# A change to a kernel

A Trainium2 kernel in Tile. Each change is traced through the code before it is run; then its result is given, and at the end why.

## The reference

~~~python
import jax, jax.numpy as jnp
from jax import lax
import numpy as np
D_MODEL = 1024
BATCH = 1
SEQ = 2048
DEPTH = 1
DEC_BATCH = 8
DEC_SEQ = 1
PAST_LEN = 512
PAGE_SIZE = 128
D_MIX = D_MODEL
D_ATT = D_MIX // 2
D_CHK = D_MIX - D_ATT
HEAD_DIM = 64
N_HEADS = D_ATT // HEAD_DIM
CHUNK = 128
CH_GROUP = 128
N_GROUPS = D_CHK // CH_GROUP
Q_BLOCK = 128
EPS = 1e-6
SCALE = HEAD_DIM ** -0.5
SPLIT_IDX = (D_ATT, 2 * D_ATT, 3 * D_ATT, 3 * D_ATT + N_HEADS, 4 * D_ATT + N_HEADS,
             4 * D_ATT + N_HEADS + D_CHK, 4 * D_ATT + N_HEADS + 2 * D_CHK)
D_IN = 4 * D_ATT + N_HEADS + 3 * D_CHK
kernel_name = 'hymba_fox_chunk_gmlp_decode_step'
def rms_norm(x, g):
    xf = x.astype(jnp.float32)
    y = xf * lax.rsqrt(jnp.mean(xf * xf, axis=-1, keepdims=True) + EPS)
    return (y * g.astype(jnp.float32)).astype(x.dtype)
def branch_inputs(x, g_norm, w_in, b_f, g_q, g_k, g_v):
    B, S, _ = x.shape
    h = rms_norm(x, g_norm)
    p = h @ w_in
    q, k, v, fz, za, u, gv, zc = jnp.split(p, SPLIT_IDX, axis=-1)
    q = rms_norm(q.reshape(B, S, N_HEADS, HEAD_DIM), g_q)
    k = rms_norm(k.reshape(B, S, N_HEADS, HEAD_DIM), g_k)
    v = v.reshape(B, S, N_HEADS, HEAD_DIM)
    logf = jax.nn.log_sigmoid((fz + b_f).astype(jnp.float32))
    u = u.reshape(B, S, N_GROUPS, CH_GROUP)
    gv = rms_norm(gv.reshape(B, S, N_GROUPS, CH_GROUP), g_v.reshape(N_GROUPS, CH_GROUP))
    return q, k, v, logf, za, u, gv, zc
def fox_prompt(q, k, v, logf):
    f32 = jnp.float32
    B, S, H, Dh = q.shape
    c = jnp.cumsum(logf, axis=1).transpose(0, 2, 1)
    kf = k.astype(f32)
    vf = v.astype(f32)
    qf = q.astype(f32)
    pos_k = jnp.arange(S)
    def block(i):
        start = i * Q_BLOCK
        qb = lax.dynamic_slice_in_dim(qf, start, Q_BLOCK, axis=1)
        cb = lax.dynamic_slice_in_dim(c, start, Q_BLOCK, axis=2)
        s = jnp.einsum('bqhd,bkhd->bhqk', qb, kf) * SCALE
        s = s + cb[:, :, :, None] - c[:, :, None, :]
        pos_q = start + jnp.arange(Q_BLOCK)
        s = jnp.where(pos_k[None, :] <= pos_q[:, None], s, -jnp.inf)
        pr = jax.nn.softmax(s, axis=-1)
        return jnp.einsum('bhqk,bkhd->bqhd', pr, vf)
    o = lax.map(block, jnp.arange(S // Q_BLOCK))
    return o.transpose(1, 0, 2, 3, 4).reshape(B, S, H, Dh)
def fox_sample(q, k, v, logf, k_past, v_past, logf_past):
    f32 = jnp.float32
    P = k_past.shape[1]
    T = q.shape[1]
    kk = jnp.concatenate([k_past.astype(f32), k.astype(f32)], axis=1)
    vv = jnp.concatenate([v_past.astype(f32), v.astype(f32)], axis=1)
    c = jnp.cumsum(jnp.concatenate([logf_past.astype(f32), logf], axis=1), axis=1).transpose(0, 2, 1)
    s = jnp.einsum('bqhd,bkhd->bhqk', q.astype(f32), kk) * SCALE
    s = s + c[:, :, P:, None] - c[:, :, None, :]
    mask = jnp.arange(P + T)[None, :] <= (P + jnp.arange(T))[:, None]
    s = jnp.where(mask, s, -jnp.inf)
    pr = jax.nn.softmax(s, axis=-1)
    return jnp.einsum('bhqk,bkhd->bqhd', pr, vv)
def chunk_mix(gv, w_s, b_s):
    B, S, G, C = gv.shape
    n = -(-S // CHUNK)
    vp = jnp.pad(gv, ((0, 0), (0, n * CHUNK - S), (0, 0), (0, 0))).reshape(B, n, CHUNK, G, C)
    w = w_s * jnp.tril(jnp.ones((CHUNK, CHUNK), w_s.dtype))
    s = jnp.einsum('gts,bnsgc->bntgc', w, vp) + b_s.T[None, None, :, :, None]
    return s.reshape(B, n * CHUNK, G, C)[:, :S]
def merge(x, attn, za, mix, u, zc, w_out):
    B, S, _ = x.shape
    a = attn.astype(x.dtype).reshape(B, S, D_ATT) * jax.nn.silu(za)
    m = (u * mix.astype(x.dtype)).reshape(B, S, D_CHK) * jax.nn.silu(zc)
    return x + jnp.concatenate([a, m], axis=-1) @ w_out
def setup_inputs(seed: int = 0) -> dict:
    key = jax.random.key(seed)
    ks = jax.random.split(key, 16)
    f32 = jnp.float32
    n_pages = PAST_LEN // PAGE_SIZE
    n_used = DEC_BATCH * n_pages
    n_phys = n_used + (n_used + 3) // 4
    nrm = jax.random.normal
    x_prompt = nrm(ks[0], (BATCH, SEQ, D_MODEL), f32)
    x_sample = nrm(ks[1], (DEC_BATCH, DEC_SEQ, D_MODEL), f32)
    cache_k = nrm(ks[2], (DEPTH, n_phys, PAGE_SIZE, N_HEADS, HEAD_DIM), f32)
    cache_v = nrm(ks[3], (DEPTH, n_phys, PAGE_SIZE, N_HEADS, HEAD_DIM), f32)
    cache_logf = jax.nn.log_sigmoid(3.0 + nrm(ks[4], (DEPTH, n_phys, PAGE_SIZE, N_HEADS), f32))
    page_table = jax.random.permutation(ks[5], n_phys)[:n_used].reshape(DEC_BATCH, n_pages).astype(jnp.int32)
    g_norm = 1.0 + 0.02 * nrm(ks[6], (DEPTH, D_MODEL), f32)
    w_in = nrm(ks[7], (DEPTH, D_MODEL, D_IN), f32) * D_MODEL ** -0.5
    b_f = 3.0 + 0.5 * nrm(ks[8], (DEPTH, N_HEADS), f32)
    g_q = 1.0 + 0.02 * nrm(ks[9], (DEPTH, HEAD_DIM), f32)
    g_k = 1.0 + 0.02 * nrm(ks[10], (DEPTH, HEAD_DIM), f32)
    g_v = 1.0 + 0.02 * nrm(ks[11], (DEPTH, D_CHK), f32)
    w_s = nrm(ks[12], (DEPTH, N_GROUPS, CHUNK, CHUNK), f32) * CHUNK ** -0.5
    b_s = 1.0 + 0.1 * nrm(ks[13], (DEPTH, N_GROUPS, CHUNK), f32)
    w_out = nrm(ks[14], (DEPTH, D_MIX, D_MODEL), f32) * D_MIX ** -0.5
    return {'x_prompt': x_prompt, 'x_sample': x_sample, 'cache_k': cache_k, 'cache_v': cache_v,
            'cache_logf': cache_logf, 'page_table': page_table, 'g_norm': g_norm, 'w_in': w_in,
            'b_f': b_f, 'g_q': g_q, 'g_k': g_k, 'g_v': g_v, 'w_s': w_s, 'b_s': b_s, 'w_out': w_out}
def reference(x_prompt, x_sample, cache_k, cache_v, cache_logf, page_table, g_norm, w_in,
              b_f, g_q, g_k, g_v, w_s, b_s, w_out):
    DB = x_sample.shape[0]
    P = page_table.shape[1] * PAGE_SIZE
    xp, xs = x_prompt, x_sample
    kp_l, vp_l, lp_l, ks_l, vs_l, ls_l, gs_l = [], [], [], [], [], [], []
    for l in range(DEPTH):
        q, k, v, logf, za, u, gv, zc = branch_inputs(xp, g_norm[l], w_in[l], b_f[l], g_q[l], g_k[l], g_v[l])
        attn = fox_prompt(q, k, v, logf)
        mix = chunk_mix(gv, w_s[l], b_s[l])
        xp = merge(xp, attn, za, mix, u, zc, w_out[l])
        kp_l.append(k); vp_l.append(v); lp_l.append(logf)
        q2, k2, v2, logf2, za2, u2, gv2, zc2 = branch_inputs(xs, g_norm[l], w_in[l], b_f[l], g_q[l], g_k[l], g_v[l])
        k_past = cache_k[l][page_table].reshape(DB, P, N_HEADS, HEAD_DIM)
        v_past = cache_v[l][page_table].reshape(DB, P, N_HEADS, HEAD_DIM)
        logf_past = cache_logf[l][page_table].reshape(DB, P, N_HEADS)
        attn2 = fox_sample(q2, k2, v2, logf2, k_past, v_past, logf_past)
        mix2 = chunk_mix(gv2, w_s[l], b_s[l])
        xs = merge(xs, attn2, za2, mix2, u2, zc2, w_out[l])
        ks_l.append(k2); vs_l.append(v2); ls_l.append(logf2); gs_l.append(gv2)
    k_prompt = jnp.stack(kp_l); v_prompt = jnp.stack(vp_l); logf_prompt = jnp.stack(lp_l)
    k_sample = jnp.stack(ks_l); v_sample = jnp.stack(vs_l); logf_sample = jnp.stack(ls_l)
    gv_sample = jnp.stack(gs_l)
    return (xp, xs, k_prompt, v_prompt, logf_prompt, k_sample, v_sample, logf_sample, gv_sample)
_drawn_inputs = setup_inputs
def setup_inputs(seed=0):
    import zlib
    import numpy as np
    out = dict(_drawn_inputs(seed))
    spreads = {}
    factors = {'cache_logf': 3.08, 'g_norm': 2.721, 'g_q': 25.047, 'g_v': 7.463}
    for name, (base, spread) in spreads.items():
        noise = np.random.default_rng([zlib.crc32(name.encode()), seed]).standard_normal(out[name].shape)
        drawn = base * np.exp(spread * noise) if base else spread * noise
        out[name] = __import__('jax').numpy.asarray(drawn.astype(out[name].dtype))
    for name, factor in factors.items():
        out[name] = (out[name] * factor).astype(out[name].dtype)
    return out
~~~

## The kernel

This version passes the check below. Parts that the changes do not touch are left out, as marked.

~~~python
from contextlib import ExitStack
import concourse.bass as bass
import concourse.tile as tile
from concourse import bass_utils, mybir
from concourse.masks import make_identity
from concourse._compat import with_exitstack
F32 = mybir.dt.float32
F32R = mybir.dt.float32r
BF16 = mybir.dt.bfloat16
I32 = mybir.dt.int32
AF = mybir.ActivationFunctionType
ALU = mybir.AluOpType
AX = mybir.AxisListType
PSUM = bass.MemoryType.PSUM
DRAM = bass.MemoryType.DRAM
P = 128
SEQ = 2048
D = 1024
KT = D // P
NT = SEQ // P
NH = 8
HD = 64
NG = 4
EPS = 1e-6
SCALE = HD ** -0.5
BIG = 1e30
DB = 8
NPG = 4
# ... lines 29 to 49 stand in the diff
               y_prompt, y_sample, k_prompt, v_prompt, logf_prompt,
               k_sample, v_sample, logf_sample, gv_sample):
    nc = tc.nc
    n_phys = cache_k.shape[1]
    x = x_prompt[0]
    xs = x_sample.rearrange("b s d -> (b s) d")
    w = w_in[0]
    wo = w_out[0]
    y = y_prompt[0]
    ys = y_sample.rearrange("b s d -> (b s) d")
    k_out = k_prompt[0, 0].rearrange("s h d -> s (h d)")
    v_out = v_prompt[0, 0].rearrange("s h d -> s (h d)")
    lf_out = logf_prompt[0, 0]
    ks_out = k_sample[0].rearrange("b s h d -> (b s) (h d)")
    vs_out = v_sample[0].rearrange("b s h d -> (b s) (h d)")
# ... lines 65 to 69 left out
    const = ctx.enter_context(tc.tile_pool(name="const", bufs=1))
    big = ctx.enter_context(tc.tile_pool(name="big", bufs=16))
    med = ctx.enter_context(tc.tile_pool(name="med", bufs=11))
    wk = ctx.enter_context(tc.tile_pool(name="wk", bufs=WK))
    sm = ctx.enter_context(tc.tile_pool(name="sm", bufs=12))
    dr = ctx.enter_context(tc.tile_pool(name="dr", bufs=1, space=DRAM))
    cnt = [0]
    def tname(t):
        cnt[0] += 1
        return f"{t}_{cnt[0]}"
    def s8(dt=F32, t="s8"):
        return big.tile([P, 2048], dt, tag="s8", name=tname(t))
    def s4(dt=F32, t="s4"):
        return med.tile([P, D], dt, tag="s4", name=tname(t))
    def raw2():
        return med.tile([P, 512], F32, tag="raw", bufs=3, name=tname("raw"))
    def s2(dt=F32, t="s2"):
        return wk.tile([P, 512], dt, tag="t2", name=tname(t))
    def small(n):
        return sm.tile([P, 8], F32, tag="sm", name=tname("sm"))[:, :n]
    pool_of = {}
    def bank(tag, n=512):
        pool, bufs = pool_of[tag]
        return pool.tile([P, n], F32, tag=tag, bufs=bufs, name=tname(tag))
    class Pe:
        clock = 0.0
        waiting = []
    def pe(ns):
        Pe.clock += ns
    def later(ns, fn):
        Pe.waiting.append((Pe.clock + ns, len(Pe.waiting), fn))
    def pump(all_=False):
        while Pe.waiting and (all_ or Pe.waiting[0][0] <= Pe.clock):
            Pe.waiting.pop(0)[2]()
    def mm(out, lhsT, rhs, start, stop, ns):
        nc.tensor.matmul(out, lhsT, rhs, start=start, stop=stop)
        pe(ns)
    def transpose(out, in_, idn):
        nc.tensor.transpose(out, in_, idn)
        pe(109)
    ctx.enter_context(tc.manual_schedule(engines={mybir.EngineType.PE}))
    ident = const.tile([P, P], F32, name="ident")
    make_identity(nc, ident)
    identb = const.tile([P, P], BF16, name="identb")
    nc.vector.tensor_copy(identb, ident)
    maskf = s2(t="maskf")[:, :P]
# ... lines 116 to 123 stand in the diff
    nc.gpsimd.memset(zero1, 0.0)
    pt_sb = const.tile([1, DB * NPG], I32, name="pt_sb")
    nc.gpsimd.dma_start(pt_sb, page_table.rearrange("b n -> (b n)").unsqueeze(0))
    gT = const.tile([P, KT], F32, name="gT")
    nc.scalar.dma_start(gT, g_norm[0].rearrange("(k p) -> p k", p=P), allow_slow_non_contiguous=True)
    gqk = const.tile([P, 2, HD], F32, name="gqk")
    nc.gpsimd.dma_start(gqk[:, 0], g_q[0].partition_broadcast(P))
    nc.gpsimd.dma_start(gqk[:, 1], g_k[0].partition_broadcast(P))
    nc.vector.tensor_scalar(gqk[:, 0], gqk[:, 0], -SCALE, None, op0=ALU.mult)
    bfb = const.tile([P, NH], F32, name="bfb")
    nc.gpsimd.dma_start(bfb, b_f[0].partition_broadcast(P))
    gvT = const.tile([P, NG], F32, name="gvT")
    nc.gpsimd.dma_start(gvT, g_v[0].rearrange("(g c) -> c g", g=NG), allow_slow_non_contiguous=True)
    bsb = const.tile([P, NG, P], F32, name="bsb")
    nc.gpsimd.dma_start(bsb.rearrange("p g t -> p (g t)"),
                        b_s[0].rearrange("g t -> (g t)").partition_broadcast(P))
    w00 = const.tile([DB, NG], F32, name="w00")
# ... lines 141 to 146 stand in the diff
    qk_lo = dr.tile([2 * 512, SEQ], F32, name="qk_lo")
    v_st = dr.tile([SEQ, NH, P], F32, name="v_st")
    mixT = dr.tile([512, SEQ], F32, name="mixT")
    mT = dr.tile([512, SEQ], F32, name="mT")
    zT = dr.tile([512, SEQ], F32, name="zT")
    aT = dr.tile([2, 512, SEQ], F32, name="aT")
    cT = dr.tile([NH, SEQ], F32, name="cT")
# ... lines 154 to 159 stand in the diff
        nc.gpsimd.tensor_scalar(r, ss, inv_n, EPS, op0=ALU.mult, op1=ALU.add)
        nc.gpsimd.tensor_tensor(r, r, mhalf[:rows, :n], op=ALU.pow)
        return r
    def split(hi, lo, src, eng):
        if eng == "act":
            nc.scalar.copy(hi, src)
        else:
            nc.gpsimd.tensor_scalar(hi, src, 1.0, 0.0, op0=ALU.mult, op1=ALU.add)
        nc.vector.tensor_tensor(lo, src, hi.bitcast(F32), op=ALU.subtract)
    def split_weights(hi, lo, src, g, eng):
        if eng == "act":
            nc.scalar.activation(hi, src, AF.Copy, scale=g)
        else:
            nc.gpsimd.tensor_scalar(hi, src, g, 0.0, op0=ALU.mult, op1=ALU.add)
        nc.vector.scalar_tensor_tensor(lo, src, g, hi.bitcast(F32), op0=ALU.mult, op1=ALU.subtract)
    def log_sigmoid(out, z, rows, n):
        a, b, c, e = (s2(t="lsig")[:rows, :n] for _ in range(4))
        nc.vector.tensor_scalar(a, z, -1.0, None, op0=ALU.mult)
        nc.vector.tensor_tensor(a, a, z, op=ALU.min)
        nc.scalar.activation(e, a, AF.Exp, bias=zero1[:rows])
        nc.vector.tensor_scalar(b, e, 2.0, None, op0=ALU.add)
        nc.vector.reciprocal(b, b)
        nc.vector.tensor_tensor(b, b, e, op=ALU.mult)
        nc.vector.tensor_tensor(a, b, b, op=ALU.mult)
        nc.vector.tensor_scalar(c, a, 1.0 / 17.0, None, op0=ALU.mult)
# ... lines 185 to 189 left out
    def load_unit(segs, raws=None):
        n = sum(m for _, m in segs)
        out = []
        for k in range(KT):
            if k % 2 == 0:
                hi, lo = (s4(F32R, t)[:, :2 * n].rearrange("p (k f) -> p k f", k=2) for t in ("wh", "wl"))
            raw = (raws[k] if raws else raw2())[:, :n]
            c0 = 0
# ... lines 198 to 204 left out
    def norm_tile(xa, xv, rows=P):
# ... lines 206 to 208 left out
        nc.scalar.activation(junk, xv, AF.Square, bias=zero1[:rows], accum_out=ss)
# ... lines 210 to 221 left out
    def turn_tile(i, hv):
# ... lines 223 to 225 left out
        hi, lo = hT[c]
        for b in range(2):
            pt = bank("tp")
# ... lines 229 to 234 left out
    def turn_sample(hv):
        pt = bank("tp")
# ... lines 237 to 241 left out
    def tok_products(unit, n, i):
        hi, lo = hT[i // 2]
        t = slice((i % 2) * P, (i % 2 + 1) * P)
        po = bank("acc")
# ... lines 246 to 252 left out
    def sample_products(unit, n, segs):
        po = bank("acc")
# ... lines 255 to 262 left out
        c0 = 0
# ... lines 264 to 266 left out
    def normed(src, n, width, rows=P):
        sq = s2(t="sq")[:rows, :n * width]
        nc.scalar.activation(sq, src, AF.Square, bias=zero1[:rows])
# ... lines 270 to 277 left out
    def mul_g(ov, a, b, gap, width, rows=P):
        nc.vector.tensor_tensor(ov[:, a:b], ov[:, a:b], gap.unsqueeze(1).to_broadcast([rows, b - a, width]),
                                op=ALU.mult)
    def qkv_tile(u, unit, i):
        po = tok_products(unit, 392 if u == 3 else 384, i)
# ... lines 283 to 285 left out
        nk = len([h for h in hs if 8 <= h < 16])
        nv = len([h for h in hs if h >= 16])
        m = nq + nk
        if m:
# ... lines 290 to 298 left out
            def turn():
                pt = bank("tp")
                for j in range(m // 2):
                    transpose(pt[:, j * P:(j + 1) * P], o[:, j * P:(j + 1) * P], ident)
                hi, lo = s2(F32R, "qkh")[:, :cols], s2(F32R, "qkl")[:, :cols]
                split(hi, lo, pt[:, :cols], "act")
                for src, dst in ((hi, qk_hi), (lo, qk_lo)):
                    nc.sync.dma_start(dst[f0:f0 + cols, t0:t0 + P].rearrange("(j p) t -> p j t", p=P),
                                      src.rearrange("p (j t) -> p j t", t=P).bitcast(F32))
            later(LAG, turn)
        if nv:
            c0 = m * HD
# ... lines 311 to 322 left out
    def gv_tile(unit, i):
        po = tok_products(unit, 512, i)
        o, ov = normed(po, NG, P)
        hi, lo = s2(F32R, "gvh"), s2(F32R, "gvl")
        split(hi, lo, o, "pool")
        def mix():
            mx = s2(t="mx")
# ... lines 330 to 344 left out
    def feat_steps(po, unit, f0, cp):
        for cc in range(2):
            hi, lo = hT[2 * cp + cc]
# ... lines 348 to 355 left out
    def run_steps(g):
        for _ in g:
            pump()
    def twice_silu(po):
        th, sz = s2(t="th"), s2(t="sz")
        nc.scalar.activation(th, po, AF.Tanh, bias=zero1, scale=0.5)
        nc.vector.scalar_tensor_tensor(sz, th, 1.0, po, op0=ALU.add, op1=ALU.mult)
# ... lines 363 to 365 left out
    def u_steps(unit, f0, f, cp, tag):
        mx = s2(t="mxu")
        nc.sync.dma_start(mx, cols_of(mixT, f, cp))
        po = bank(tag)
        yield from feat_steps(po, unit, f0, cp)
        nc.vector.scalar_tensor_tensor(mx, mx, 0.5, po, op0=ALU.mult, op1=ALU.mult)
        return mx
    def zc_steps(unit, f0, f, cp, tag, mx):
        po = bank(tag)
        yield from feat_steps(po, unit, f0, cp)
        sz = twice_silu(po)
        nc.gpsimd.tensor_tensor(mx, mx, sz, op=ALU.mult)
        nc.sync.dma_start(cols_of(mT, f, cp), mx)
    def za_steps(unit, f0, f, cp, tag):
        po = bank(tag)
        yield from feat_steps(po, unit, f0, cp)
        nc.sync.dma_start(cols_of(zT, f, cp), twice_silu(po))
    def uz_steps(uu, fu, uc, fc, f, cp, tag):
# ... lines 384 to 389 stand in the diff
        log_sigmoid(lf, fz_all.rearrange("p n h -> p (n h)"), P, NT * NH)
        lf3 = lf.rearrange("p (n h) -> p n h", h=NH)
        nc.sync.dma_start(lf_out.rearrange("(n p) h -> p n h", p=P), lf3, allow_slow_non_contiguous=True)
        def turn():
            for b in range(4):
                pt = bank("tp")
                for j in range(4):
                    transpose(pt[:NH, j * P:(j + 1) * P], lf3[:, 4 * b + j], ident)
                lT, cs = s2(t="lT")[:NH], s2(t="cs")[:NH]
                nc.scalar.copy(lT, pt[:NH])
                nc.vector.tensor_tensor_scan(cs, ones8, lT, 0.0 if b == 0 else last[:, b - 1:b],
# ... lines 401 to 406 stand in the diff
    am_s = dr.tile([B, D], F32, name="am_s")
    z_s = dr.tile([B, 512], F32, name="z_s")
    o_s = dr.tile([B, 512], F32, name="o_s")
    def silu2(z):
        th = s2(t="th")[:B]
        nc.scalar.activation(th, z, AF.Tanh, bias=zero1[:B], scale=0.5)
        nc.vector.scalar_tensor_tensor(th, th, 1.0, z, op0=ALU.add, op1=ALU.mult)
        return th
    def from_ps(o, n=512):
        t = s2(t="ps")[:B, :n]
        nc.sync.dma_start(t, p_s[:, o:o + n])
        return t
    def decode_gate():
        gvn, _ = normed(from_ps(OGV), NG, P, rows=B)
        gvb = s2(t="gvb")[:B]
        nc.sync.dma_start(gvb, g_v[0].partition_broadcast(B))
        nc.vector.tensor_tensor(gvn, gvn, gvb, op=ALU.mult)
        nc.sync.dma_start(gvs_out, gvn)
        m2 = s2(t="m2")[:B]
        m3 = m2.rearrange("p (g c) -> p g c", g=NG)
        nc.vector.tensor_tensor(m3, gvn.rearrange("p (g c) -> p g c", g=NG),
                                w00.unsqueeze(2).to_broadcast([B, NG, P]), op=ALU.mult)
        nc.vector.tensor_tensor(m3, m3, bsb[:B, :, 0:1].to_broadcast([B, NG, P]), op=ALU.add)
        nc.vector.scalar_tensor_tensor(m2, m2, 0.5, from_ps(OU), op0=ALU.mult, op1=ALU.mult)
        nc.vector.tensor_tensor(m2, m2, silu2(from_ps(OZC)), op=ALU.mult)
# ... lines 432 to 455 left out
    def page_loads(b, half, jobs):
        prev = dmas.pop(0)
        for g in range(2):
            at = pt_sb[0:1, b * NPG + 2 * half + g:b * NPG + 2 * half + g + 1]
            with (tc.issue_after(prev.ins) if prev is not None else ExitStack()):
                reg = nc.sync.value_load(at, min_val=0, max_val=n_phys - 1)
            for src, dst in jobs:
                ins = nc.sync.dma_start(dst(g), src[bass.ds(reg, 1)].rearrange("o p f -> (o p) f"))
        dmas.append(ins)
    def decode_attention():
        keep = s4(t="keep")
        lfp, sc, prT = (keep[:, i * NPG * BH:(i + 1) * NPG * BH].rearrange("p (n m) -> p n m", n=NPG)
                        for i in range(3))
        for b in range(B):
            qb = s2(t="qb")
            nc.sync.dma_start(qb, q_s[b].partition_broadcast(P))
            for half in range(2):
                kb = s4(t="kb")
                page_loads(b, half, [(ck, lambda g: kb[:, g * 512:(g + 1) * 512]),
                                     (clf, lambda g: lfp[:, 2 * half + g, b * NH:(b + 1) * NH])])
                k3 = kb.rearrange("p (g f) -> p g f", g=2)
                nc.gpsimd.tensor_tensor(k3, k3, qb.unsqueeze(1).to_broadcast([P, 2, 512]), op=ALU.mult)
                nc.vector.tensor_reduce(sc[:, 2 * half:2 * half + 2, b * NH:(b + 1) * NH],
# ... lines 479 to 484 stand in the diff
        for g in range(NPG):
            transpose(pt[:BH, g * P:(g + 1) * P], lfp[:, g], ident)
        nc.scalar.copy(lfT, pt[:BH])
        nc.vector.tensor_tensor_scan(cc, one, lfT, 0.0, op0=ALU.mult, op1=ALU.add)
        pt = bank("tp")
        for g in range(NPG):
            transpose(pt[:BH, g * P:(g + 1) * P], sc[:, g], ident)
        lg = s2(t="lg")[:BH]
        nc.vector.tensor_tensor(lg, cc, pt[:BH], op=ALU.add)
        own = small(8)[:BH]
        nc.sync.dma_start(own[:, 0:1], tiny[0].rearrange("b (h o) -> (b h) o", o=1))
        nc.sync.dma_start(own[:, 1:2], tiny[1].rearrange("b (h o) -> (b h) o", o=1))
        nc.vector.tensor_tensor(own[:, 0:1], own[:, 0:1], own[:, 1:2], op=ALU.add)
        nc.vector.tensor_tensor(own[:, 0:1], own[:, 0:1], cc[:, 511:512], op=ALU.add)
        nc.vector.tensor_reduce(own[:, 2:3], lg, axis=AX.X, op=ALU.min)
        nc.vector.tensor_tensor(own[:, 2:3], own[:, 2:3], own[:, 0:1], op=ALU.min)
        nc.scalar.activation(lg, lg, AF.Exp, bias=own[:, 2:3], scale=-1.0, accum_out=own[:, 3:4])
        nc.scalar.activation(own[:, 4:5], own[:, 0:1], AF.Exp, bias=own[:, 2:3], scale=-1.0)
        nc.vector.tensor_tensor(own[:, 5:6], own[:, 3:4], own[:, 4:5], op=ALU.add)
        nc.vector.reciprocal(own[:, 6:7], own[:, 5:6])
        nc.vector.tensor_scalar(lg, lg, own[:, 6:7], None, op0=ALU.mult)
        nc.vector.tensor_tensor(own[:, 7:8], own[:, 4:5], own[:, 6:7], op=ALU.mult)
# ... lines 507 to 517 stand in the diff
        for b in range(B):
            vbs = []
            for half in range(2):
                vb = s4(t="vb")
                page_loads(b, half, [(cv, lambda g: vb[:, g * 512:(g + 1) * 512])])
                v4 = vb.rearrange("p (g n d) -> p g n d", g=2, n=NH)
                pr = prT[:, 2 * half:2 * half + 2, b * NH:(b + 1) * NH]
                nc.gpsimd.tensor_tensor(v4, v4, pr.unsqueeze(3).to_broadcast([P, 2, NH, HD]), op=ALU.mult)
                nc.gpsimd.tensor_tensor(vb[:, :512], vb[:, :512], vb[:, 512:], op=ALU.add)
                vbs.append(vb[:, :512])
                yield
            nc.gpsimd.tensor_tensor(vbs[0], vbs[0], vbs[1], op=ALU.add)
            hi, lo = s2(F32R, "vh"), s2(F32R, "vl")
# ... lines 531 to 538 stand in the diff
            later(8000, summed)
    def decode_out():
        am = s4(t="am")[:B]
        a2 = am[:, :512]
        nc.sync.dma_start(am[:, 512:], am_s[:, 512:])
        prs = small(NH)[:B]
        nc.sync.dma_start(prs, tiny[2])
        nc.vector.tensor_tensor(a2.rearrange("p (n d) -> p n d", n=NH),
                                from_ps(OV).rearrange("p (n d) -> p n d", n=NH),
                                prs.unsqueeze(2).to_broadcast([B, NH, HD]), op=ALU.mult)
        ob, zb = s2(t="ob")[:B], s2(t="zb")[:B]
        nc.sync.dma_start(ob, o_s)
        nc.sync.dma_start(zb, z_s)
        nc.vector.tensor_tensor(a2, a2, ob, op=ALU.add)
        nc.vector.scalar_tensor_tensor(a2, a2, 0.5, zb, op0=ALU.mult, op1=ALU.mult)
        return am
    def out_sample(am):
        pt = bank("tp")
        for k in range(KT):
            transpose(pt[:, k * B:(k + 1) * B], am[:, k * P:(k + 1) * P], ident[:B, :B])
        p3 = pt[:, :KT * B].rearrange("p (k t) -> p k t", k=KT)
        amT = s2(F32R, "amTs")[:, :KT * 40].rearrange("p (k t) -> p k t", k=KT)
        nc.vector.memset(amT.bitcast(F32), 0.0)
        split(amT[:, :, 0:B], amT[:, :, 32:32 + B], p3, "act")
        xys = s4(t="xys")[:B]
# ... lines 564 to 581 left out
    with ExitStack() as p1:
        psa = p1.enter_context(tc.tile_pool(name="psa", bufs=2, space=PSUM, reuse_waits="tile"))
        pool_of.update(acc=(psa, 4), tp=(psa, 2), pm=(psa, 2))
# ... lines 585 to 592 left out
        nc.gpsimd.affine_select(wsr3, wsr3, pattern=[[0, NG], [-1, P]], compare_op=ALU.is_ge, fill=0.0,
                                base=0, channel_multiplier=1)
# ... lines 595 to 600 left out
        for pos, u in enumerate(order):
            unit = units.pop(u)
            nxt = order[pos + 1] if pos + 1 < len(order) else None
# ... lines 604 to 632 left out
                            run_steps(uz_steps(unit, f * P, unit, 256 + f * P, 2 * (u - 5) + f, cp, "acc"))
                    else:
                        for f in range(4):
                            run_steps(za_steps(unit, f * P, f, cp, "acc"))
# ... lines 637 to 640 left out
        pump(all_=True)
    p2 = ctx.enter_context(ExitStack())
    psb = p2.enter_context(tc.tile_pool(name="psb", bufs=1, space=PSUM, reuse_waits="tile"))
    pool_of.update(sc=(psb, NSC), tp=(psb, NTP), av=(psb, NAV), fl=(psb, 1))
    def fill_weights(o):
        hi, lo = (s4(F32R, t).rearrange("p (k f) -> p k f", k=KT) for t in ("fh", "fl"))
        for half in range(2):
# ... lines 648 to 654 left out
            nc.gpsimd.tensor_tensor(lo[:, sl], raw, hi[:, sl].bitcast(F32), op=ALU.subtract)
        return [(hi[:, k], lo[:, k]) for k in range(KT)]
    def filler():
        jobs = [(o + f * P, f) for f in range(4) for o in (OZA, OU, OZC)] if NCP < 4 else []
        nxt = fill_weights(jobs[0][0]) if jobs else None
        mxs = {}
        for n, (o, f) in enumerate(jobs):
            unit = nxt
            if n + 1 < len(jobs):
                nxt = fill_weights(jobs[n + 1][0])
            for cp in range(NCP, 4):
                if n % 3 == 0:
                    yield from za_steps(unit, 0, f, cp, "fl")
                elif n % 3 == 1:
                    mxs[cp] = yield from u_steps(unit, 0, f, cp, "fl")
                else:
                    yield from zc_steps(unit, 0, f, cp, "fl", mxs.pop(cp))
                yield 0
    fgen = filler()
    debt, hold = [0.0], [0.0]
    def fill(ns):
        debt[0] += ns
        while debt[0] > 0 and Pe.clock >= hold[0]:
            got = next(fgen, None)
            if got is None:
                return
# ... lines 681 to 848 stand in the diff
    p2.close()
    psc = ctx.enter_context(tc.tile_pool(name="psc", bufs=1, space=PSUM, reuse_waits="tile"))
    pool_of.update(acc=(psc, 5), tp=(psc, 3))
    wo_hl = []
    for k in range(KT):
        if k < 7:
            t = s8(F32R, "wo")
            hi, lo = t[:, :D], t[:, D:]
        else:
            hi, lo = s4(F32R, "woh"), s4(F32R, "wol")
        for b in range(2):
            raw = raw2()
            nc.sync.dma_start(raw, wo[k * P:(k + 1) * P, b * 512:(b + 1) * 512])
            split(hi[:, b * 512:(b + 1) * 512], lo[:, b * 512:(b + 1) * 512], raw, "pool" if b else "act")
        wo_hl.append((hi, lo))
    def rows_of(t, t0):
        return t[:, t0:t0 + P].rearrange("(k p) t -> p k t", p=P)
    def out_tile(i):
        t0 = i * P
        az = s4(t="az")
        a4, z4 = (az[:, b * 512:(b + 1) * 512].rearrange("p (k t) -> p k t", k=4) for b in range(2))
        m4, r4, b4 = (s2(t=t).rearrange("p (k t) -> p k t", k=4) for t in ("m4", "r4", "b4"))
        nc.sync.dma_start(a4, rows_of(aT[0], t0))
        nc.sync.dma_start(b4, rows_of(aT[1], t0))
# ... lines 873 to 882 left out
        hi, lo = (s4(F32R, t).rearrange("p (k t) -> p k t", k=KT) for t in ("amh", "aml"))
# ... lines 884 to 898 left out
    for i, g in enumerate(outs):
        for _ in g:
            pump()
        if i == 12:
            gs = out_sample(am)
# ... lines 904 to 911 left out
def kernel(**inputs):
# ... lines 913 to 919 left out
    for name in _INS:
        a = _np.ascontiguousarray(inputs[name])
        arrays[f"in_{name}_dram"] = a
        args.append(nc.dram_tensor(f"in_{name}_dram", a.shape, _mybir.dt.from_np(a.dtype), kind="ExternalInput").ap())
    for i, (shape, dtype) in enumerate(_OUTS):
        dt = _mybir.dt.from_np(_np.dtype(dtype))
        args.append(nc.dram_tensor(f"out_{i}_dram", shape, dt, kind="ExternalOutput").ap())
# ... lines 927 to 930 left out
~~~

## The check

Each version is built for the chip and then run in the instruction-level simulator with its race detector on. The run must end, and the outputs must be finite and agree with the reference within bounds. A version can fail by a data race, a semaphore race, a deadlock, NaN or inf, wrong values, a read of memory that it has not written, or a refusal by the build. The simulator fills memory that was never written with NaN and refuses most reads of bytes that still belong to an earlier tile. Tile gives a tile its slot at its first write; tiles of one tag take their slots in the order in which the code first writes them, while other ready work may be reordered; a deadlock over slots is found when the kernel is built.

## Change 1, to the kernel above

~~~diff
--- before.py
+++ after.py
@@ -29,21 +29,20 @@
 D_IN = 3592
 OQ, OK, OV, OF = 0, 512, 1024, 1536
 OZA, OU, OGV, OZC = 1544, 2056, 2568, 3080
-EXPW = 2048
-NE = SEQ // EXPW
-NCP = 3
-PAIRS = (7, 0, 6, 1, 5, 2, 4, 3)
-FILL = 0.2
+NCP = 2
+FILL = 0.85
 LAG = 4600.0
-AVLAG = 2
-LEAD = 0.0
-SCW = 1
-POOLQ = 0
-WK = 11
+AVLAG = 3
+WK = 10
 FGAP = 3000.0
 NSC = 3
 NTP = 2
 NAV = 2
+KB0 = (0, 4, 12, 24)
+QCS = (0, 1, 2, 3)
+POOLSUM = (1, 3)
+MLEAD = 1.15
+DEC = 7
 @with_exitstack
 def hymba_step(ctx, tc, x_prompt, x_sample, cache_k, cache_v, cache_logf, page_table, g_norm, w_in,
                b_f, g_q, g_k, g_v, w_s, b_s, w_out,
@@ -116,8 +115,13 @@
     nc.gpsimd.memset(maskf, 0.0)
     nc.gpsimd.affine_select(maskf, maskf, pattern=[[-1, P]], compare_op=ALU.is_ge, fill=BIG,
                             base=0, channel_multiplier=1)
-    maskb = const.tile([P, P], BF16, name="maskb")
-    nc.vector.tensor_copy(maskb, maskf)
+    maskb = const.tile([P, 2, P], BF16, name="maskb")
+    nc.vector.tensor_copy(maskb[:, 0], maskf)
+    maskg = s2(t="maskg")[:, :P]
+    nc.gpsimd.memset(maskg, 0.0)
+    nc.gpsimd.affine_select(maskg, maskg, pattern=[[1, P]], compare_op=ALU.is_ge, fill=BIG,
+                            base=0, channel_multiplier=-1)
+    nc.vector.tensor_copy(maskb[:, 1], maskg)
     mhalf = const.tile([P, 8], F32, name="mhalf")
     nc.gpsimd.memset(mhalf, -0.5)
     zero1 = const.tile([P, 1], F32, name="zero1")
@@ -141,6 +145,8 @@
     nc.gpsimd.dma_start(w00, w_s[0][:, 0, 0].partition_broadcast(DB), allow_slow_non_contiguous=True)
     fz_all = const.tile([P, NT, NH], F32, name="fz_all")
     last = const.tile([NH, 4], F32, name="last")
+    kbias = const.tile([P, NH, 40], F32, name="kbias")
+    qref = const.tile([P, NH, 4], F32, name="qref")
     wst = s4(F32R, "wst").rearrange("s (g t) -> s g t", g=NG)
     hTs = const.tile([P, KT, 40], F32R, name="hTs")
     qk_hi = dr.tile([2 * 512, SEQ], F32, name="qk_hi")
@@ -154,6 +160,9 @@
     rT = dr.tile([NH, SEQ], F32, name="rT")
     p_s = dr.tile([DB, D_IN], F32, name="p_s")
     q_s = dr.tile([DB, 512], F32, name="q_s")
+    ones_d = dr.tile([2, SEQ], F32, name="ones_d")
+    mrow = dr.tile([NH, 2, SEQ], F32, name="mrow")
+    lastd = dr.tile([NH, 4], F32, name="lastd")
     tiny = dr.tile([3, DB, NH], F32, name="tiny")
     def rstd_of(ss, n, rows, inv_n):
         r = small(n)[:rows]
@@ -384,6 +393,10 @@
         mx = yield from u_steps(uu, fu, f, cp, tag)
         yield from zc_steps(uc, fc, f, cp, tag, mx)
     def gates():
+        css = []
+        on = s2(t="on")[:8]
+        nc.vector.memset(on, 1.0)
+        nc.sync.dma_start(ones_d.rearrange("r (n t) -> (r n) t", n=4), on)
         ones8 = s2(t="ones8")[:NH]
         nc.vector.memset(ones8, 1.0)
         lf = s2(t="lf")[:, :NT * NH]
@@ -401,6 +414,21 @@
                                              op0=ALU.mult, op1=ALU.add)
                 nc.vector.tensor_copy(last[:, b:b + 1], cs[:, 511:512])
                 nc.sync.dma_start(cT[:, b * 512:(b + 1) * 512], cs)
+                css.append(cs)
+            later(8000, turn_back)
+        def turn_back():
+            nc.sync.dma_start(lastd, last)
+            nc.vector.memset(qref, 0.0)
+            nc.sync.dma_start(qref[:, :, 1:4], lastd[:, 0:3].partition_broadcast(P),
+                              allow_slow_non_contiguous=True)
+            pt = bank("tp")
+            for n in range(NT):
+                transpose(pt[:, n * NH:(n + 1) * NH], css[n // 4][:, (n % 4) * P:(n % 4 + 1) * P], ident[:NH, :NH])
+            cK = pt[:, :NT * NH].rearrange("p (n h) -> p h n", h=NH)
+            for c in range(4):
+                o, n = KB0[c], 4 * c + 4
+                nc.vector.tensor_tensor(kbias[:, :, o:o + n], qref[:, :, c:c + 1].to_broadcast([P, NH, n]),
+                                        cK[:, :, :n], op=ALU.subtract)
         later(8000, turn)
     B = DB
     BH = DB * NH
@@ -479,6 +507,7 @@
                                         kb.rearrange("p (g n d) -> p g n d", g=2, n=NH), axis=AX.X, op=ALU.add)
                 yield
         yield
+        run_av(0)
         one, lfT, cc = (s2(t=t)[:BH] for t in ("one", "lfT", "cc"))
         nc.vector.memset(one, 1.0)
         pt = bank("tp")
@@ -507,11 +536,12 @@
         nc.sync.dma_start(tiny[2].rearrange("b (h o) -> (b h) o", o=1), own[:, 7:8])
         yield
         yield
+        run_av(0)
         pt = bank("tp")
         for g in range(NPG):
             transpose(pt[:, g * BH:(g + 1) * BH], lg[:, g * P:(g + 1) * P], ident[:BH, :BH])
         nc.scalar.copy(prT, pt[:, :NPG * BH].rearrange("p (n m) -> p n m", n=NPG))
-        onef, oner = keep[:, 768:896], const.tile([P, P], F32R, name="oner")
+        onef, oner = keep[:, 768:776], const.tile([P, 8], F32R, name="oner")
         nc.vector.memset(onef, 1.0)
         nc.vector.tensor_copy(oner, onef)
         yield
@@ -531,8 +561,8 @@
             split(hi, lo, vbs[0], "pool")
             def summed(b=b, hi=hi, lo=lo):
                 po = bank("tp")
-                mm(po, oner, hi, True, False, 216)
-                mm(po, oner, lo, False, True, 216)
+                mm(po[:8], oner, hi, True, False, 216)
+                mm(po[:8], oner, lo, False, True, 216)
                 t = s2(t="ob")[:1]
                 nc.scalar.copy(t, po[:1])
                 nc.sync.dma_start(o_s[b:b + 1], t)
@@ -681,168 +711,158 @@
             if got == 0:
                 hold[0] = Pe.clock + FGAP
             debt[0] -= got
-    def load_head(h, gate=None):
-        def load(dst, src):
-            ins = nc.sync.dma_start(dst, src)
-            if gate is not None:
-                tc.add_manual_dep(ins.ins, gate.ins.name,
-                                  mybir.DependencyInfo(mybir.DependencyClass.NoSync, mybir.DependencyReason.DATA),
-                                  reason="the rows of the head before have their space")
-        k1, q1, q2 = s8(F32R, "k1"), s8(F32R, "q1"), s8(F32R, "q2")
-        nb, vst = s8(t="nb"), s8(F32R, "vst")
-        a, b = h * HD, 512 + h * HD
-        for dst, src in ((k1[:HD], qk_hi[b:b + HD]), (k1[HD:], qk_lo[b:b + HD]),
-                         (q1[:HD], qk_hi[a:a + HD]), (q1[HD:], qk_hi[a:a + HD]),
-                         (q2[:HD], qk_lo[a:a + HD]), (q2[HD:], qk_lo[a:a + HD])):
-            load(dst.bitcast(F32), src)
-        load(nb, cT[h].partition_broadcast(P))
+    aux = s8(t="aux")
+    def load_head(h):
+        k1, nb, k2, vst = s8(F32R, "k1"), s8(t="nb"), s8(F32R, "k2"), s8(F32R, "vst")
+        b = 512 + h * HD
+        nc.sync.dma_start(k1[:HD].bitcast(F32), qk_hi[b:b + HD])
+        nc.sync.dma_start(k1[HD:].bitcast(F32), qk_lo[b:b + HD])
+        nc.sync.dma_start(nb, cT[h].partition_broadcast(P))
+        nc.sync.dma_start(k2[:HD].bitcast(F32), qk_hi[b:b + HD])
+        nc.sync.dma_start(k2[HD:HD + 2].bitcast(F32), ones_d)
         v3 = vst.rearrange("p (n e) -> p n e", e=P)
-        load(v3.bitcast(F32), v_st[:, h].rearrange("(n p) e -> p n e", p=P))
-        sums = sm.tile([P, NE, NT], F32, tag="sums", bufs=2, name=tname("sums"))
-        return dict(h=h, k1=k1, q1=q1, q2=q2, nb=nb, vst=v3, sums=sums)
+        nc.sync.dma_start(v3.bitcast(F32), v_st[:, h].rearrange("(n p) e -> p n e", p=P))
+        return dict(h=h, k1=k1, k2=k2, nb=nb, vst=v3)
     def pieces(nk):
         n = (nk + 511) // 512
         if nk % n == 0 and (nk // n) % 2 == 0 and nk // n >= 256:
-            cut = [(a * (nk // n), nk // n) for a in range(n)]
-        else:
-            cut = [(a * 512, min(512, nk - a * 512)) for a in range(n)]
-        return [cut[a:a + SCW] for a in range(0, n, SCW)]
-    def scores(hd, j, rows):
-        for i in (2 * j, 2 * j + 1):
-            nk = (i + 1) * P
-            row = s8(t="row") if i >= 8 else s4(t="row")
-            mn = small(4)
-            grp = pieces(nk)
-            for n, g in enumerate(grp):
-                sp = bank("sc", 512 * SCW)
-                for b, (c0, m) in enumerate(g):
-                    out = sp[:, b * 512:b * 512 + m]
-                    ns = max(m * 0.422, 213 if m <= 128 else 0)
-                    keys = hd["k1"][:, c0:c0 + m]
-                    mm(out, hd["q1"][:, i * P:(i + 1) * P], keys, True, False, ns)
-                    if c0 + m == nk:
-                        mm(sp[:, b * 512 + m - P:b * 512 + m], identb, maskb, False, False, 56)
-                    mm(out, hd["q2"][:, i * P:(i + 1) * P], keys, False, True, ns)
-                c0, c1 = g[0][0], g[-1][0] + g[-1][1]
-                m = g[0][1]
-                if len(g) == 1 or m == 512:
-                    parts = [x_[:, lo_:lo_ + c1 - c0] for x_, lo_ in ((row, c0), (sp, 0), (hd["nb"], c0))]
-                else:
-                    parts = [row[:, c0:c1].rearrange("p (b m) -> p b m", b=2),
-                             sp.rearrange("p (b m) -> p b m", b=2)[:, :, :m],
-                             hd["nb"][:, c0:c1].rearrange("p (b m) -> p b m", b=2)]
-                ins = nc.vector.tensor_tensor_reduce(out=parts[0], in0=parts[1], in1=parts[2], scale=1.0,
-                                               scalar=(3.0e38 if n == 0 else mn[:, n - 1:n]),
-                                               op0=ALU.add, op1=ALU.min, accum_out=mn[:, n:n + 1])
-                if i == 9 and n == 0:
-                    hd["gate"] = ins
-                yield (c1 - c0) * 0.844
-            ne = (nk + EXPW - 1) // EXPW
-            for e in range(NE):
-                if e < ne:
-                    es = slice(e * nk // ne, (e + 1) * nk // ne)
-                    nc.scalar.activation(row[:, es], row[:, es], AF.Exp, bias=mn[:, len(grp) - 1:len(grp)], scale=-1.0,
-                                         accum_out=hd["sums"][:, e, i:i + 1])
-                else:
-                    nc.gpsimd.memset(hd["sums"][:, e, i:i + 1], 0.0)
-            rows.append(row)
+            return [(a * (nk // n), nk // n) for a in range(n)]
+        return [(a * 512, min(512, nk - a * 512)) for a in range(n)]
+    def load_queries(h, c, twice):
+        t = s2(F32R, "q1") if twice else s4(F32R, "q2")
+        a, cs = h * HD, slice(c * 512, (c + 1) * 512)
+        nc.sync.dma_start(t[:HD, :512].bitcast(F32), qk_hi[a:a + HD, cs])
+        nc.sync.dma_start(t[HD:, :512].bitcast(F32), qk_hi[a:a + HD, cs])
+        if not twice:
+            nc.sync.dma_start(t[:HD, 512:].bitcast(F32), qk_lo[a:a + HD, cs])
+            nc.sync.dma_start(t[HD:HD + 2, 512:].bitcast(F32), mrow[h, :, cs])
+        return t
+    def maxima(hd):
+        h = hd["h"]
+        mn = sm.tile([P, NT], F32, tag="mn", bufs=2, name=tname("mn"))
+        nxt = load_queries(h, 0, True)
+        for c in range(4):
+            q = nxt
+            if c < 3:
+                nxt = load_queries(h, c + 1, True)
+            for i in range(4 * c, 4 * c + 4):
+                part = small(4)
+                cut = pieces((i + 1) * P)
+                for n, (c0, m) in enumerate(cut):
+                    sp = bank("tp")[:, :m]
+                    end = n == len(cut) - 1
+                    mm(sp, q[:, (i % 4) * P:(i % 4 + 1) * P], hd["k1"][:, c0:c0 + m], True, not end, max(m, 256) * 0.422)
+                    if end:
+                        mm(sp[:, m - P:], identb, maskb[:, 0], False, True, 56)
+                    nc.vector.tensor_tensor_reduce(out=sp, in0=sp, in1=hd["nb"][:, c0:c0 + m], scale=1.0,
+                                                   scalar=(3.0e38 if n == 0 else part[:, n - 1:n]),
+                                                   op0=ALU.add, op1=ALU.min,
+                                                   accum_out=mn[:, i:i + 1] if end else part[:, n:n + 1])
+                    yield m * 0.422
+        md = sm.tile([P, NT], F32, tag="md", bufs=2, name=tname("md"))
+        mx = sm.tile([P, 2, NT], F32R, tag="mx", bufs=2, name=tname("mx"))
+        nc.gpsimd.tensor_tensor(md.rearrange("p (c n) -> p c n", c=4), qref[:, h].unsqueeze(2).to_broadcast([P, 4, 4]),
+                                mn.rearrange("p (c n) -> p c n", c=4), op=ALU.subtract)
+        nc.gpsimd.tensor_scalar(mx[:, 0], md, 1.0, 0.0, op0=ALU.mult, op1=ALU.add)
+        nc.gpsimd.tensor_tensor(mx[:, 1], md, mx[:, 0].bitcast(F32), op=ALU.subtract)
+        def turn():
+            pt = bank("tp")
+            transpose(pt[:2 * NT, :P], mx.rearrange("p r n -> p (r n)").bitcast(F32), ident)
+            t = s2(t="mt")[:2 * NT, :P]
+            nc.scalar.copy(t, pt[:2 * NT, :P])
+            nc.sync.dma_start(mrow[h].rearrange("r (n p) -> (r n) p", p=P), t)
+        later(2500, turn)
     avq = []
-    nsplit = [0]
     def run_av(keep):
         while len(avq) > keep:
             avq.pop(0)()
-    def values(hd, j, rows):
-        st = {}
-        for a in range(j + 1):
-            fin = a == j
+    def values(hd):
+        h = hd["h"]
+        rs = sm.tile([P, NT], F32, tag="rs", bufs=2, name=tname("rs"))
+        nxt = load_queries(h, QCS[0], False)
+        for at, c in enumerate(QCS):
+            q = nxt
+            if at < 3:
+                nxt = load_queries(h, QCS[at + 1], False)
+            acc = aux[:, (at % 2) * 512:(at % 2 + 1) * 512]
+            st = {}
+            for kt in range(4 * c + 4):
+                n0 = max(0, kt - 4 * c) * P
+                ns = max(512 - n0, 256) * 0.422
+                sp = bank("sc")
+                ks = slice(kt * P, (kt + 1) * P)
+                mm(sp[:, n0:], hd["k1"][:, ks], q[:, n0:512], True, False, ns)
+                if kt >= 4 * c:
+                    mm(sp[:, n0:n0 + P], identb, maskb[:, 1], False, False, 56)
+                mm(sp[:, n0:], hd["k2"][:HD + 2, ks], q[:HD + 2, 512 + n0:], False, True, ns)
+                p = acc if kt == 0 else s2(t="p")
+                nc.scalar.activation(p[:, n0:], sp[:, n0:], AF.Exp, bias=kbias[:, h, KB0[c] + kt:KB0[c] + kt + 1], scale=-1.0)
+                hi, lo = s2(F32R, "ph"), s2(F32R, "pl")
+                split(hi[:, n0:], lo[:, n0:], p[:, n0:], "act")
+                if kt > 0:
+                    (nc.gpsimd if c in POOLSUM else nc.vector).tensor_tensor(acc[:, n0:], acc[:, n0:], p[:, n0:], op=ALU.add)
+                def step(kt=kt, hi=hi, lo=lo, n0=n0, ns=ns, acc=acc, c=c, st=st):
+                    if kt == 0:
+                        st["av"] = bank("av")
+                    av, fin = st["av"], kt == 4 * c + 3
+                    mm(av[:, n0:], hd["vst"][:, kt], hi[:, n0:], kt == 0, False, ns)
+                    mm(av[:, n0:], hd["vst"][:, kt], lo[:, n0:], False, fin, ns)
+                    if fin:
+                        t = s2(t="at")
+                        nc.scalar.copy(t, av)
+                        for e in range(2):
+                            o = h * HD
+                            nc.sync.dma_start(aT[e, o:o + HD, c * 512:(c + 1) * 512], t[e * HD:(e + 1) * HD])
+                        pt = bank("tp")
+                        for j in range(4):
+                            transpose(pt[:, j * P:(j + 1) * P], acc[:, j * P:(j + 1) * P], ident)
+                        nc.vector.tensor_reduce(rs[:, 4 * c:4 * c + 4], pt.rearrange("p (j k) -> p j k", j=4),
+                                                axis=AX.X, op=ALU.add)
+                avq.append(step)
+                c0 = Pe.clock
+                run_av(AVLAG)
+                yield 2 * ns + Pe.clock - c0
+        def done():
+            nc.vector.reciprocal(rs, rs)
             pt = bank("tp")
-            blocks = [(0, 2 * a), (1, 2 * a)] + ([(1, 2 * a + 1)] if fin else [(0, 2 * a + 1), (1, 2 * a + 1)])
-            for n, (r, kt) in enumerate(blocks):
-                transpose(pt[:, n * P:(n + 1) * P], rows[r][:, kt * P:(kt + 1) * P], ident)
-            n = len(blocks) * P
-            hi, lo = s2(F32R, "ph"), s2(F32R, "pl")
-            nsplit[0] += 1
-            if POOLQ and nsplit[0] % POOLQ == 0:
-                pf = s2(t="pf")[:, :n]
-                nc.scalar.copy(pf, pt[:, :n])
-                nc.gpsimd.tensor_scalar(hi[:, :n], pf, 1.0, 0.0, op0=ALU.mult, op1=ALU.add)
-                nc.gpsimd.tensor_tensor(lo[:, :n], pf, hi[:, :n].bitcast(F32), op=ALU.subtract)
-            else:
-                split(hi[:, :n], lo[:, :n], pt[:, :n], "act")
-            def step(a=a, fin=fin, hi=hi, lo=lo):
-                if a == 0:
-                    st["av"] = bank("av")
-                av = st["av"]
-                for src in (hi, lo):
-                    mm(av[:, :256], hd["vst"][:, 2 * a], src[:, :256], a == 0 and src is hi, False, 109)
-                    if fin:
-                        mm(av[:, P:256], hd["vst"][:, 2 * a + 1], src[:, 256:384], False, src is lo, 109)
-                    else:
-                        mm(av[:, :256], hd["vst"][:, 2 * a + 1], src[:, 256:], False, False, 109)
-                if fin:
-                    t = s2(t="at")[:, :256]
-                    nc.scalar.copy(t, av[:, :256])
-                    for e in range(2):
-                        o = hd["h"] * HD
-                        nc.sync.dma_start(aT[e, o:o + HD, j * 256:(j + 1) * 256], t[e * HD:(e + 1) * HD])
-            avq.append(step)
-            c0 = Pe.clock
-            run_av(AVLAG)
-            yield 437 + Pe.clock - c0
-        if j == PAIRS[-1]:
-            def done():
-                r = hd["sums"][:, 0]
-                for e in range(1, NE):
-                    nc.vector.tensor_tensor(r, r, hd["sums"][:, e], op=ALU.add)
-                nc.vector.reciprocal(r, r)
-                pt = bank("tp")
-                transpose(pt[:NT, :P], r, ident)
-                t = s2(t="rt")[:NT, :P]
-                nc.scalar.copy(t, pt[:NT, :P])
-                nc.sync.dma_start(rT[hd["h"]].rearrange("(n p) -> n p", p=P), t)
-            avq.append(done)
-    def merge(gs, ratio, tail):
-        sg, vg = gs
-        stot, vtot = tail
-        sdone = vdone = 0.0
-        while sg or vg:
-            if sg and (not vg or sdone / stot <= vdone / vtot + LEAD):
-                c = next(sg, None)
+            transpose(pt[:NT, :P], rs, ident)
+            t = s2(t="rt")[:NT, :P]
+            nc.scalar.copy(t, pt[:NT, :P])
+            nc.sync.dma_start(rT[h].rearrange("(n p) -> n p", p=P), t)
+        avq.append(lambda: later(2000, done))
+    MT = 17408 * 0.422
+    VT = 17408 * 0.422 * 4
+    tiles = [0]
+    def merge(vg, mg, ratio):
+        vdone = mdone = 0.0
+        while vg or mg:
+            if mg and (not vg or mdone / MT <= vdone / VT * MLEAD):
+                c = next(mg, None)
                 if c is None:
-                    sg = None
+                    mg = None
                     continue
-                sdone += c
+                mdone += c
             else:
                 c = next(vg, None)
                 if c is None:
                     vg = None
                     continue
                 vdone += c
+                tiles[0] += 1
+                if tiles[0] % DEC == 0:
+                    next(dgen, None)
             fill(c * ratio)
             pump()
-    def s_total(j):
-        return (4 * j + 3) * P * 0.844
-    def v_total(j):
-        return (j + 1) * 873.0
     heads = {0: load_head(0)}
-    behind = []
     dgen = decode_attention()
+    merge(None, maxima(heads[0]), 2.0)
     for h in range(NH):
         hd = heads.pop(h)
-        for j in PAIRS:
-            rows = []
-            vg, vt = None, 1.0
-            if len(behind) == 2:
-                vt = v_total(behind[0][1])
-                vg = values(*behind.pop(0))
-            merge((scores(hd, j, rows), vg), FILL, (s_total(j), vt))
-            next(dgen, None)
-            behind.append((hd, j, rows))
-            if j == 4 and h + 1 < NH:
-                heads[h + 1] = load_head(h + 1, hd["gate"])
-    for b in behind:
-        merge((None, values(*b)), FILL, (1.0, v_total(b[1])))
+        if h + 1 < NH:
+            heads[h + 1] = load_head(h + 1)
+        merge(values(hd), maxima(heads[h + 1]) if h + 1 < NH else None, FILL)
     run_av(0)
+    pump(all_=True)
     hold[0] = 0.0
     while next(fgen, None) is not None:
         pass
~~~

### Trace

1. Hunks in order.
   - Constants: `NCP` 3→2, `FILL` .85, `AVLAG` 3, `WK` 10 (tag t2), plus `KB0`, `QCS`, `MLEAD`, `DEC`.
   - `maskb` becomes [P,2,P].
   - New const tiles `kbias` [P,8,40] and `qref`.
   - New DRAM tiles `ones_d`, `mrow` [8,2,2048] and `lastd`.
   - `gates` keeps four `cs` tiles and adds `turn_back`.
   - `decode_attention` gains two `run_av(0)` calls, and `oner` narrows to 8 columns.
   - The phase 2 rewrite: `aux`, `load_head`, `load_queries`, `maxima`, `values`, `merge` and the head loop.

2. Masks and bias. `maskb[:, 1]` keeps column − partition ≥ 0, and `sp` in `values` has keys on partitions, so keys after the query get BIG and exp gives 0. `KB0=(0,4,12,24)` with n = 4, 8, 12, 16 ends at 40, which matches `kbias`. `qref` column 0 is the memset and columns 1:4 come from `lastd`. The exponent is s − qref + mn + qref − c_k, at most about 0. The algebra closes.

3. Space. Added: `maskb` 256 B, `kbias` 1280 B, `qref` 128 B, tags mn/md/mx/rs 128+128+256+128 = 640 B. Removed: `sums` 128 B, `oner` 480 B, one t2 slot 2048 B. The sum falls.

4. Tag s8, 16 slots. With `NCP=2`, chunks 4..7 of `hT` hold 8. While head h runs, k1, k2 and vst of h (3), four tiles of h+1 and `aux` (1) make 16; nb(h) is free after `maxima(h)`. The pending AV steps can still hold vst(h−1) when `load_head(h+1)` is written. The `vst` load then waits, and those steps need only work that does not depend on it. No cycle appears.

5. Tag t2, 10 slots. Three pending steps hold 6, q1 holds 2, and the new p, hi, lo ask for 3 more. Is 11 > 10 a deadlock? AV(kt−3) follows scores(kt) on PE and needs only its own older pair, so it frees two slots. With two held `mxs` tiles the pipeline still drains AV by AV. In `gates`, `ones8`, `lf`, `lT` and four `cs` make 7, plus waiting `o` tiles; the loop around the call is left out, so that stays open.

6. Operands. `k2[:HD + 2, ks]` has 66 rows, written by `qk_hi` (64) and `ones_d` (2). `q[:HD + 2, 512 + n0:]` has rows from `qk_lo` (64) and `mrow` (2). The `tensor_tensor_reduce` has one PSUM input and one SBUF input. The pool sums touch SBUF only, as the Trainium skill requires of GpSimd. `acc` at kt = 0 has n0 = 0, so all 512 columns are written before any add.

7. Who writes `mrow` before it is read? The only writer is `nc.sync.dma_start(mrow[h].rearrange(...), t)`, inside `turn`, which `maxima` defers by `later(2500, turn)`. The reader is `nc.sync.dma_start(t[HD:HD + 2, 512:].bitcast(F32), mrow[h, :, cs])`, written at the first `next` of `values`. Dependencies follow the order in which instructions are traced, so `turn` must be pumped before that first `next`.

8. Heads h ≥ 1. `maxima(h+1)` ends once vdone ≥ VT/1.15 = 25552. Summed by hand, vdone is about 24750 after tile 31 of a head and 25615 after tile 32. So the tail runs after tile 32, with over 6000 ns of values left. That covers 2500 ns unless the front of the unsorted `Pe.waiting` holds it back. `summed` is deferred 8000 ns. Counting yields, `summed` for b is queued at decode call 23+2b, that is tiles 161, 175, ..., 231, .... Tile 231 is tile 31 of head 5. About 7460 ns of values and 488 ns of maxima follow, 7948 in total, and the first piece of the next maxima adds 164 before a pump: 8112 ≥ 8000. It clears by a hair.

9. Head 0. The order is `merge(None, maxima(heads[0]), 2.0)`, then `load_head(1)`, then `merge(values(hd), maxima(heads[1]), FILL)`. On the exhausted generator the first merge runs `mg = None; continue` and leaves without a pump. `turn` has just been queued at clock + 2500.
   In the second merge, 0 ≤ 0 picks maxima(1) first: one piece of 128 columns, 108 + 56 = 164 ns, then `fill` and `pump`. Now mdone > 0 and vdone = 0, so `values(0)` runs next, and its `load_queries(0, 0, False)` reads `mrow[0, :, 0:512]`. `load_queries` for chunk 1 follows at once. Only 164 ns of the 2500 has passed unless the filler adds some.

10. Can the filler add 2336 ns there? One `cp` job is about 24 products of 512 columns, some 5186 ns, followed by `yield 0` and a hold of `FGAP` = 3000 ns. The exact yields of `feat_steps` are left out, but those products set their sum.
    At ratio 2.0 job 1 is spent over about 2592 ns of maxima. The hold then covers about 2760 ns of maxima plus masks. Debt near 5500 releases job 2 in one burst, and a new hold begins. About 1990 ns of maxima plus three masks remain, roughly 2160 ns < 3000. The maxima end inside the hold, about 840 ns short, and 164 ns does not end it. `fill` therefore adds nothing and `pump` pops nothing.

11. Does anything else order the pair? `pump(all_=True)` stands at the end of phase 1 and after the whole head loop, not between these merges. The `run_av(0)` calls in decode come at later calls and do not pump. Nothing writes `mrow` earlier; it has no memset. So the traced read of rows 64 and 65 precedes the only write, and no wait can order it behind that write.

12. Consequence. The rows enter `mm(sp[:, n0:], hd["k2"][:HD + 2, ks], q[:HD + 2, 512 + n0:], ...)`. Unwritten bytes are NaN and would reach every score of head 0's first chunks, but the unwritten read itself comes first.

13. Weighing. The early read of `mrow[0]` holds on every schedule, since it lies in the order the Python code emits instructions; only a filler cost far from the estimate would hide it. The open t2 question in `gates` is only a possibility. The forecast is a read of memory not yet written, with NaN as its visible form if only values are tested.

Verdict before the run: it reads memory that it has not written, or goes out of bounds (chance of passing: 13 in 100).

### Result

The version produced NaN or inf.

~~~text
NonfiniteError: mrow_132 has 1024 nan elements, 100%
~~~

## Trying a fix

Steps 7, 9 and 11 found it. `mrow_132` is `mrow`; 1024 elements are two rows times 512 columns, the slice `mrow[0, :, 0:512]` read by `load_queries` before `turn` has written it. Every head's `values` needs its row writer traced first, including the heads that step 8 clears only narrowly.

~~~diff
--- before.py
+++ after.py
@@ -858,4 +858,5 @@
     merge(None, maxima(heads[0]), 2.0)
     for h in range(NH):
+        pump(all_=True)
         hd = heads.pop(h)
         if h + 1 < NH:
~~~

The flush traces each head's `turn`, hence both rows of `mrow[h]`, before `values` reads them, so the read waits for the write. It can also bring `summed` or `done` forward; both have their operands by then. At a boundary, six pending split tiles, two `mxs` and `mt` make nine of ten t2 slots, and `lg` could make ten. The main risks are that tight count and a numerical fault that the NaN hid; the printed score algebra closes, so passing is likely. Chance of passing: 80 in 100.

The patched version passed the check.

The run confirms that the flush before each head's `values` closes the fault and that slots suffice; it was not run on a chip. It cures the fault and gives up only the delay of closures still waiting at a head boundary. The message names no head or chunk, so `mrow[0, :, 0:512]` is inferred. "`summed` or `done` forward" is wrong for `done`: it is queued early in the next head and emitted well before that boundary. "`lg` could make ten" is wrong too: `lg` is written at tile 126 and last read at tile 140, both inside head 3, so it is held at no boundary. The count also leaves out `vh` and `vl`, which a waiting `summed` holds; by step 8's count one still waits at the end of head 5. A flush right after `merge(None, maxima(heads[0]), 2.0)` would mend head 0 alone.

## Why change 1 failed

The deciding rule comes from the code: a deferred write not yet emitted precedes nothing, and Tile orders only accesses that it has traced. Before the change, the deferred writes that phase 2 loads, such as those of `qk_hi`, had all been emitted once `pump(all_=True)` at the end of phase 1 had run. A chip would be harmed as well: the emitted program loads head 0's maxima rows from DRAM bytes that no instruction has yet written (not run).

The trace in hindsight. Step 9 decided it, with step 7 naming the writer and reader and step 11 excluding any other order; these steps hold. The message reports the unwritten read as NaN in `mrow` itself, as step 13 allowed ("NaN as its visible form").

Step 8's "over 6000 ns of values left" does not hold for every head. Head 0 starts with an empty `avq`, so maxima(1) ends after its tile 34 with about 4600 ns left. In head 3 the two `run_av(0)` calls of decode, at tiles 126 and 140, run steps that no yield counts, so maxima(4) ends after that head's tile 36 with about 2900 ns left. Both still exceed 2500.

Step 10 rested on an estimate. The yields of `feat_steps` are left out, so the filler's 5186 ns per job was inferred; the result is consistent with it for head 0. The repair makes step 8's narrow margin irrelevant. The patched version settles the slot question that step 5 left open: it builds and runs with the same tags.

To carry over. When a producer is queued behind an estimated clock and its consumer is emitted directly, trace by hand the first trip and each trip whose timing differs, and find the pump that must emit the write before the read. Pay attention to a loop that leaves by `continue` without pumping.
